# A change to a kernel

A Trainium2 kernel in raw Bass. Each change is traced through the code before it is run; then its result is given, and at the end why.

## The inputs

From the reference program:

~~~python
D_MODEL = 1024
BATCH = 1
SEQ = 256
DEPTH = 1
DEC_BATCH = 8
DEC_SEQ = 8
PAST_LEN = 2048
PAGE_SIZE = 128
GLA_HEADS = 4
GLA_DK = D_MODEL // 8
GLA_DV = D_MODEL // 4
GLA_KEY = GLA_HEADS * GLA_DK
GLA_VAL = GLA_HEADS * GLA_DV
GATE_RANK = 16
GATE_NORMALIZER = 16.0
GLA_CHUNK = 64
RMS_EPS = 1e-6
POOL_GROUPS = 4
POOL_WIDTH = D_MODEL // 2
POOL_GC = POOL_WIDTH // POOL_GROUPS
POOL_WINDOWS = (2, 4, 8, 16)
POOL_WMAX = 16
POOL_BUF = POOL_WMAX - 1
N_EXPERTS = 32
TOP_K = 4
D_FF = D_MODEL
SWIGLU_LIMIT = 7.0
GLU_ALPHA = 1.702
MOE_BLOCK = 128
LN_EPS = 1e-5
DEEPNORM_ALPHA = (2.0 * DEPTH) ** 0.25
DEEPNORM_BETA = (8.0 * DEPTH) ** -0.25
IN_SIZES = (GLA_KEY, GLA_KEY, GLA_VAL, GATE_RANK, GLA_VAL, POOL_WIDTH, D_MODEL, D_MODEL)
N_IN = sum(IN_SIZES)
kernel_name = 'gla_pool_gated_moe_deepnorm_step'
~~~

The reference program's inputs, by name, type and shape:

~~~text
x_prompt: float32 [1, 256, 1024]
x_sample: float32 [8, 8, 1024]
state_gla: float32 [1, 8, 4, 128, 256]
state_pool: float32 [1, 8, 15, 512]
w_in: float32 [1, 1024, 5648]
w_gk2: float32 [1, 16, 512]
b_gk: float32 [1, 512]
gla_norm_w: float32 [1, 256]
w_branch_gla: float32 [1, 1024, 1024]
w_pool_grp: float32 [1, 4, 128, 128]
pool_scale: float32 [1, 512]
w_branch_pool: float32 [1, 512, 1024]
b_gates: float32 [1, 2048]
w_out: float32 [1, 1024, 1024]
ln1_g: float32 [1, 1024]
ln1_b: float32 [1, 1024]
w_router: float32 [1, 1024, 32]
b_router: float32 [1, 32]
w_gu: float32 [1, 32, 1024, 2048]
b_gu: float32 [1, 32, 2048]
w_down: float32 [1, 32, 1024, 1024]
b_down: float32 [1, 32, 1024]
ln2_g: float32 [1, 1024]
ln2_b: float32 [1, 1024]
~~~

## The kernel

This version passes the check below. Parts that the changes do not touch are left out, as marked.

~~~python
from contextlib import ExitStack
import concourse.bass as bass
from concourse import mybir
D = 1024
KC = D // 128
NP, B, L = 256, 8, 8
NS = B * L
NT = NP + NS
HEADS, DK, DV = 4, 128, 256
C = 64
PBUF = 15
NE, TOPK = 32, 4
# ... lines 13 to 15 left out
ALPHA = 2.0 ** 0.25
LIMIT, GLU_ALPHA = 7.0, 1.702
RMS_EPS, LN_EPS = 1e-6, 1e-5
TILES = [(0, 128), (128, 128), (256, 64)]
# ... lines 20 to 34 left out
UNIT_NO = {u: n for n, u in enumerate(MIX_UNITS)}
# ... lines 36 to 39 left out
PRODUCTS = ([("k", i) for i in range(4)] + [("lr",)] + [("q", 0)]
# ... lines 41 to 52 left out
            + [("rk", 1), ("cnt",), ("gwt",)])
NO = {p: n for n, p in enumerate(PRODUCTS)}
# ... lines 55 to 63 left out
UNIT_SEQ = {unit_at(n): n for n in range(NE * EXP_UNITS)}
# ... lines 65 to 67 left out
for _name, _n in (("ident", 128), ("ones", 128), ("pmask", 128), ("smask", 64), ("upto", 128),
# ... lines 69 to 71 left out
def constants():
# ... lines 73 to 79 left out
    put("ident", p[:, None] == i)
# ... lines 81 to 133 left out
SLOT_T = 8376
WS = 8696
LOW1 = 8704
SG = 9728
# ... lines 138 to 150 left out
def build(nc, x_p, x_s, state_gla, state_pool, w_gk2, w_grp,
# ... lines 152 to 159 left out
    with ExitStack() as ctx:
# ... lines 161 to 168 left out
        ar = ctx.enter_context(nc.sbuf_tensor("arena", [128, ARENA], f32))
# ... lines 170 to 173 left out
        ps = [ctx.enter_context(nc.psum_tensor(f"bank{i}", [128, 512], f32)) for i in range(8)]
        def reg(at, n, *dims, p=128, p0=0):
            v = ar[p0:p0 + p, at:at + n]
            if len(dims) == 1:
                v = v.rearrange("p (a b) -> p a b", a=dims[0])
            if len(dims) == 2:
                v = v.rearrange("p (a b c) -> p a b c", a=dims[0], b=dims[1])
            return v
# ... lines 182 to 184 left out
        ident = cst("ident")
# ... lines 186 to 217 left out
        spb = reg(SP, 512, p=B * PBUF)
        wgrp = reg(SP + 512, 512, 4)
        wrt = reg(WRT, 256, KC)
        pool_out_p = ar[0:PBUF, SP + 1024:SP + 1536]
        pool_out_s = ar[0:NS, SS:SS + 512]
        ln1 = (reg(KR, D), reg(BB, D))
        ln2 = (reg(LN2, D), reg(LN2 + D, D))
        LN2_FREE = (NE - 1) * UP_UNITS + 1
        LATER_AT = SLOTS - EXP_UNITS
        wlr = reg(KE, KC * 16, KC)
        wgk2 = ar[0:16, KE + 128:KE + 640]
        lrt = ar[0:16, KE + 640:KE + 960]
# ... lines 230 to 236 stand in the diff
        dec = reg(DEC, 48, HEADS)
        brt = reg(BR, NE)
        y = reg(Y, 3 * D, 3)
        hrow = y
        h_parts = ([ar_r[:, HIGH_H + t * D:HIGH_H + (t + 1) * D] for t in range(3)],
                   [ar_r[:, at:at + D] for at in (LOW0, LOW1, LOW2)])
        xgt = reg(XGT, 2048, KC)
        onehot = ar_r[:, OH:OH + 768].rearrange("p (a t s) -> p a t s", a=2, t=3)
        ident_r = ar_r[:, IDR:IDR + 128]
        actt = reg(ACTT, 512, KC)
        g1 = reg(G1, 512, KC)
        u1 = reg(U1, 512, KC)
        sg = reg(SG, 512, KC)
# ... lines 250 to 252 left out
        slot_t = (ar_r[:, SLOT_T:SLOT_T + NT], ar_r[:, GWT:GWT + NT])
# ... lines 254 to 275 left out
        bank_full = [sem(f"bank{i}_full") for i in range(8)]
        bank_free = [sem(f"bank{i}_free") for i in range(8)]
# ... lines 278 to 332 left out
        soft4_done = sem("soft4_done")
        gwt_ready = sem("gwt_ready")
        lists_ready = sem("lists_ready")
        yb_full = sem("yb_full")
        yb_used = sem("yb_used")
# ... lines 338 to 347 left out
        ident_ready = sem("ident_ready")
        rows_zero = sem("rows_zero")
        bdn_high = sem("bdn_high")
        bdn_ready = sem("bdn_ready")
        gw_step = sem("gw_step")
# ... lines 353 to 362 left out
        gate_ready = sem("gate_ready")
        swish_ready = sem("swish_ready")
# ... lines 365 to 369 left out
        def full(name):
            n = NO[name]
            return bank_full[n % 8], n // 8 + 1
        def freed(name):
            return bank_free[NO[name] % 8]
        def bank(name):
            return ps[NO[name] % 8]
# ... lines 377 to 392 left out
        for n, (kind, i) in enumerate(MIX_UNITS[:NSPLIT - 2]):
# ... lines 394 to 428 left out
        ex = [ps[(i + EX0) % 8] for i in range(8)]
        block = ctx.enter_context(nc.Block())
        @block.sync
        def _(sp):
# ... lines 433 to 435 left out
            for n, (kind, i) in enumerate(MIX_UNITS):
# ... lines 437 to 465 left out
            first = UNIT_SEQ[(True, 3, 0)]
            for n in range(SLOTS, first):
                next_unit(n)
            with sp.Fori(0, (NE - 3) // PERIOD) as loop:
                m = sp.snap(loop)
                for n in range(first, first + PERIOD * EXP_UNITS):
# ... lines 472 to 493 left out
        def _(pool):
# ... lines 495 to 537 left out
            for t in range(2):
                pool.wait_ge(y_scaled, t + 1)
                for half in range(2):
                    part = y[:, t, half * 512:(half + 1) * 512]
# ... lines 542 to 544 left out
        def _(pe):
            mm = nc.tensor.matmul
            def claim(name):
                n = NO[name]
                if n >= 8:
                    pe.wait_ge(bank_free[n % 8], n // 8)
                return ps[n % 8]
# ... lines 552 to 554 left out
            def weights_times(kind, i, rhs, chunks=KC, per_unit=2, between=None):
# ... lines 556 to 559 left out
                f0 = (i % per_unit) * 128
# ... lines 561 to 636 left out
            for t, (t0, n) in enumerate(TILES):
                o = claim(("kt", t))
                for h in range(HEADS):
                    last = nc.tensor.transpose(o[0:n, h * 128:(h + 1) * 128], k[:, h, t0:t0 + n], ident)
                last.then_inc(full(("kt", t))[0], 1)
            for h in range(HEADS):
                outs = [claim(("o", h, vc)) for vc in range(2)]
                pe.wait_ge(ss_in[h], 16)
                def old_states(vc):
                    def one(b):
                        s0 = NP + b * L
                        mm(outs[vc][:, s0:s0 + L], ss_st[h % 2][:, b, vc * 128:(vc + 1) * 128],
                           q[:, h, s0:s0 + L], start=b == 0, stop=False, skip_group_check=True)
                    return one
                weights_times("g", 2 * h, xt, between=old_states(0))
# ... lines 652 to 654 left out
                for half in range(2):
                    o = claim(("kv", h, half))
                    for c2 in range(2):
                        p0 = half * C
                        last = mm(o[:, c2 * DV:(c2 + 1) * DV], klt[p0:p0 + C, c2, h * 128:(h + 1) * 128],
                                  v[p0:p0 + C, c2, h * DV:(h + 1) * DV], start=True, stop=True)
                    last.then_inc(full(("kv", h, half))[0], 1)
                weights_times("g", 2 * h + 1, xt, between=old_states(1))
# ... lines 663 to 665 left out
                for vc in range(2):
                    o = outs[vc]
                    f0 = h * DV + vc * 128
                    for t, (t0, n) in enumerate(TILES):
                        mm(o[:, t0:t0 + n], v[0:n, t, f0:f0 + 128], at_[0:n, t, h * n:(h + 1) * n],
                           start=False, stop=False, skip_group_check=True)
                    for c in range(1, NP // C):
                        last = mm(o[:, c * C:(c + 1) * C], sp_st[:, h % 2, c - 1, vc * 128:(vc + 1) * 128],
# ... lines 674 to 677 left out
                for i in range(4):
                    o = claim(("kvs", h, i))
                    for half in range(2):
                        last = mm(o[:, half * DV:(half + 1) * DV], klm[:, 2 * i + half, :],
# ... lines 682 to 686 left out
                o = claim(("rms", h))
                for vc in range(2):
                    last = mm(o[:, 0:NT], cst("ones"), sq[:, vc, :], start=vc == 0, stop=vc == 1)
# ... lines 690 to 696 left out
            o = claim(("pb",))
            for g in range(4):
                last = nc.tensor.transpose(o[:, g * 120:(g + 1) * 120], spb[:, g * 128:(g + 1) * 128],
                                           ident[0:120, 0:120])
            last.then_inc(full(("pb",))[0], 1)
            pe.wait_ge(u_ready, 4)
            o = claim(("up",))
            for g in range(4):
                last = nc.tensor.transpose(o[0:PBUF, g * 128:(g + 1) * 128], up_pad[:, g, NP:NP + PBUF], ident)
            last.then_inc(full(("up",))[0], 1)
            pe.wait_ge(po_ready, 1)
            o = claim(("us",))
            for g in range(4):
                last = nc.tensor.transpose(o[0:NS, g * 128:(g + 1) * 128], po[:, g, NP:NT], ident)
# ... lines 711 to 713 left out
            for g in range(4):
                pe.wait_ge(po_ready, g + 2)
                o = claim(("grp", g))
                mm(o[:, 0:NT], wgrp[:, g, :], po[:, g, :], start=True, stop=True).then_inc(full(("grp", g))[0], 1)
# ... lines 718 to 722 left out
            def turn_h(t, h_count):
                n = TILES[t][1]
                for half in range(2):
                    pe.wait_ge(h_ready, h_count + half)
                    o = claim(("ht", t, half))
                    for c in range(4):
                        f0 = (4 * half + c) * 128
                        last = nc.tensor.transpose(o[:, c * n:(c + 1) * n], hrow[0:n, t, f0:f0 + 128], ident[0:n, 0:n])
                    last.then_inc(full(("ht", t, half))[0], 1)
            def router(t, ht_count):
                t0, n = TILES[t]
                pe.wait_ge(ht_ready, ht_count)
                o = claim(("lg", t))
                for c in range(KC):
                    last = mm(o[0:n, 0:NE], ot[:, c, t0:t0 + n], wrt[:, c, :], start=c == 0, stop=c == KC - 1)
                last.then_inc(full(("lg", t))[0], 1)
            def ranks(t, mask_count):
                pe.wait_ge(mask_ready, mask_count)
                o = claim(("rk", t))
                before = ORDER[:ORDER.index(t)]
                for s in before:
                    n = TILES[s][1]
                    mm(o[:, 0:NE], cst("ones", p=n), msk[0:n, s, :], start=s == ORDER[0], stop=False)
                n = TILES[t][1]
                mm(o[:, 0:NE], cst("upto", p=n), msk[0:n, t, :], start=not before, stop=True)\
                    .then_inc(full(("rk", t))[0], 1)
            def released(i):
                n = (i + EX0) % 8
                pe.wait_ge(bank_free[n], LAST_USE[n])
            def first_gather(tiles, half, first):
                for c in range(4 * half, 4 * half + 4):
                    for t in tiles:
                        for a in range(2):
                            last = mm(ex[6 + half][:, (c % 4) * 128:(c % 4 + 1) * 128], h_parts[a][t][:, c * 128:(c + 1) * 128],
                                      onehot[:, 0, t, :], start=first and t == tiles[0] and a == 0 and c % 4 == 0,
                                      stop=not first and a == 1, skip_group_check=True)
                return last
            def keep_clock(n):
                for _ in range(n):
                    mm(spare[:, :], h_parts[0][0][:, 0:128], h_parts[0][0][:, 0:512], start=True, stop=True)
# ... lines 763 to 778 left out
            released(6)
            released(7)
# ... lines 781 to 785 left out
            spare = claim(("gwt",))
# ... lines 787 to 792 left out
            o = claim(("cnt",))
            for t, (t0, n) in enumerate(TILES):
                last = mm(o[0:1, 0:NE], cst("ones", p=n, n=1), msk[0:n, t, :], start=t == 0, stop=t == 2)
            last.then_inc(full(("cnt",))[0], 1)
            keep_clock(2)
            def gather_pair(pair):
                for c in range(KC):
                    for t in range(3):
                        for a in range(2):
                            last = mm(ex[6 + c // 4][:, (c % 4) * 128:(c % 4 + 1) * 128],
                                      h_parts[a][t][:, c * 128:(c + 1) * 128], onehot[:, pair, t, :],
                                      start=t == 0 and a == 0, stop=t == 2 and a == 1)
                    if c % 4 == 3:
                        last.then_inc(gathered, 1)
            def gather_four(half):
                for c in range(4):
                    f0 = (4 * half + c) * 128
                    for t in range(3):
                        for a in range(2):
                            last = mm(ex[6 + c // 2][:, (c % 2) * 256:(c % 2 + 1) * 256], h_parts[a][t][:, f0:f0 + 128],
                                      onehot[:, :, t, :], start=t == 0 and a == 0, stop=t == 2 and a == 1)
                last.then_inc(gathered, 1)
            def turn_slots(pair):
                for t, (t0, n) in enumerate(TILES):
                    mm(ex[5][:, t0:t0 + n], onehot[:, pair, t, :], ident_r[:, 0:n], start=True, stop=True)
                for t in range(3):
                    for a in range(2):
                        last = mm(ex[5][:, NT:NT + NE], onehot[:, pair, t, :], gw_parts[a][:, t, :],
                                  start=t == 0 and a == 0, stop=t == 2 and a == 1)
                last.then_inc(slots_turned, 1)
            def expert_up(where, block, gathers=None, between=()):
                for j in range(UP_UNITS):
# ... lines 825 to 829 left out
                    for c in range(2):
                        for i in range(2):
                            for side in range(2):
                                last = mm(ex[i][side * CAP:(side + 1) * CAP, :],
# ... lines 834 to 837 left out
                    if j % 2 and between:
                        between[j // 2]()
            def turn_up(idx):
                pe.wait_ge(hg_ready, idx + 1)
                for c in range(4):
                    nc.tensor.transpose(ex[2][:, c * 128:(c + 1) * 128], hg[:, c * 128:(c + 1) * 128], ident)
                pe.wait_ge(hu_ready, idx + 1)
                for c in range(4):
                    last = nc.tensor.transpose(ex[3][:, c * 128:(c + 1) * 128], hu[:, c * 128:(c + 1) * 128], ident)
                last.then_inc(turned, 1)
            def expert_down(idx, where, between=None):
                pe.wait_ge(act_ready, idx + 1)
                for j in range(DOWN_UNITS):
                    pos, landing = where(j)
                    pe.wait_ge(*landing)
                    w = slot_view(pos).rearrange("p (c n) -> p c n", c=4)
                    for c in range(4):
                        for side in range(2):
                            last = mm(ex[4][side * CAP:(side + 1) * CAP, :], actt[:, 4 * j + c, :],
                                      w[:, c, side * 512:(side + 1) * 512], start=j == 0 and c == 0,
                                      stop=j == DOWN_UNITS - 1 and c == 3)
                    last.then_inc(down_used, 1)
                    if j == 0 and between is not None:
                        between()
            def units(is_up, e, m=None):
                def where(j):
                    n = UNIT_SEQ[(is_up, e, j)]
                    return n % SLOTS, landed(n, m)
                return where
            def scatter(pair, of_quad, blocks, part):
                pe.wait_ge(res_ready, blocks)
                pe.wait_ge(slot_ready, pair + 1)
                for i in range(3 * part, 3 * part + 3):
                    t, half = i // 2, i % 2
                    t0 = (0, 128, NT - 128)[t]
                    if i >= 3:
                        pe.wait_ge(added, pair * 6 + i - 2)
                    for a in range(2):
# ... lines 876 to 894 stand in the diff
                pe.wait_ge(slot_ready, 2 * quad + 1)
                expert_down(e + 1, units(False, 4 * q + 1, m), between=lambda: turn_slots(1))
            def second_pair(q, m=None, last=False):
                quad = q if m is None else m + q
                e = 4 * quad + 2
                turn_up(e)
                pe.wait_ge(slot_ready, 2 * quad + 2)
                expert_up(units(True, 4 * q + 3, m), 3,
                          between=[lambda: scatter(2 * quad, 0, e, 0), lambda: scatter(2 * quad, 0, e, 1)])
                def gather_first():
                    pe.wait_ge(onehot_ready, quad + 3)
                    pe.wait_ge(added, 12 * quad + 6)
                    gather_four(0)
                if last:
                    pe.wait_ge(act_ready, e + 1)
                    turn_up(e + 1)
                    expert_down(e, units(False, 4 * q + 2, m))
                else:
                    expert_down(e, units(False, 4 * q + 2, m), between=gather_first)
                    pe.wait_ge(xgt_ready, 2 * quad + 5)
                    gather_four(1)
                    turn_up(e + 1)
                    expert_up(units(True, 4 * q + 4, m), 0, gathers=quad + 3)
                pe.wait_ge(res_ready, e + 1)
                expert_down(e + 1, units(False, 4 * q + 3, m))
            pe.wait_ge(onehot_ready, 1)
            pe.wait_ge(parts_ready, 3)
            for half in range(2):
                first_gather(ORDER[2:], half, False).then_inc(gathered, 1)
# ... lines 924 to 946 stand in the diff
                m = pe.snap(loop)
                first_pair(1, m)
                second_pair(1, m)
            first_pair(NE // PERIOD - 1)
            second_pair(NE // PERIOD - 1, last=True)
            scatter(NE // 2 - 1, 1, NE, 0)
            scatter(NE // 2 - 1, 1, NE, 1)
            pe.wait_ge(lists_ready, 1)
            count = pe.value_load(n_later[0:1, 0:1], min_val=0, max_val=RANKS)
            with pe.If(count > 0):
                with pe.Fori(0, count) as loop:
                    b = pe.snap(loop)
                    pe.wait_ge(added, b * 6 + 6 * (NE // 2))
                    pe.wait_ge(onehot_ready, b + NE // 4 + 2)
                    gather_pair(0)
                    turn_slots(0)
                    expert_up(lambda j: (LATER_AT + j, landed_later(LATER_AT + j, b)), 0, gathers=b + NE // 4 + 2)
                    turn_up(b + NE)
                    expert_down(b + NE, lambda j: (LATER_AT + UP_UNITS + j, landed_later(LATER_AT + UP_UNITS + j, b)))
                    scatter(b + NE // 2, 0, b + NE + 1, 0)
                    scatter(b + NE // 2, 0, b + NE + 1, 1)
        @block.scalar
        def _(act):
            A = nc.scalar.activation
            steps = [0]
            def link(ins):
                steps[0] += 1
                ins.then_inc(act_step, 1)
                act.wait_ge(act_step, steps[0])
# ... lines 976 to 993 left out
            for i in range(4):
                act.wait_ge(*full(("k", i)))
                A(k[:, i, :], bank(("k", i))[:, 0:NT], ACT.Copy).then_inc(freed(("k", i)), 1)
                high_after(("k", i))
            act.wait_ge(*full(("lr",)))
            A(lrt, bank(("lr",))[0:16, 0:NT], ACT.Copy).then_inc(lr_ready, 1)
            act.wait_ge(lr_ready, 1)
            act.sem_inc(freed(("lr",)), 1)
            for i in range(4):
                act.wait_ge(*full(("q", i)))
                A(q[:, i, :], bank(("q", i))[:, 0:NT], ACT.Copy, scale=float(DK) ** -0.5)\
                    .then_inc(freed(("q", i)), 1)
                high_after(("q", i))
            act.sem_inc(qk_in, 1)
            act.wait_ge(z_ready, 1)
            link(A(ee[:, :, :], ee[:, :, :], ACT.Exp, scale=-1.0))
# ... lines 1010 to 1012 left out
            def keep_v(j):
                for t, (t0, n) in enumerate(TILES):
                    act.wait_ge(*full(("v", j, t)))
                    A(v[0:n, t, j * 256:(j + 1) * 256], bank(("v", j, t))[128 - n:, 0:256], ACT.Copy)\
# ... lines 1017 to 1026 left out
            for t, (t0, n) in enumerate(TILES):
                act.wait_ge(*full(("kt", t)))
                A(klt[0:n, t, :], bank(("kt", t))[0:n, :], ACT.Copy).then_inc(klt_ready, 1)
            act.wait_ge(klt_ready, 3)
            for t in range(3):
                act.sem_inc(freed(("kt", t)), 1)
            for name in PRODUCTS[NO[("v", 0, 0)]:NO[("v", 3, 2)] + 1]:
                act.wait_ge(freed(name), NO[name] // 8 + 1)
            act.sem_inc(v_ready, 1)
            for h in range(HEADS):
                for i in (2 * h, 2 * h + 1):
                    act.wait_ge(*full(("g", i)))
                    A(gs[:, i, :], bank(("g", i))[:, 0:NT], ACT.Sigmoid).then_inc(sig_ready, 1)
# ... lines 1040 to 1042 left out
                for vc in range(2):
                    act.wait_ge(*full(("o", h, vc)))
                    A(sq[:, vc, :], bank(("o", h, vc))[:, 0:NT], ACT.Square).then_inc(sq_ready, 1)
                    A(ot[:, 2 * h + vc, :], bank(("o", h, vc))[:, 0:NT], ACT.Copy).then_inc(freed(("o", h, vc)), 1)
                for i in (2 * h, 2 * h + 1):
                    act.wait_ge(*full(("ga", i)))
                    A(ga[i], bank(("ga", i))[:, 0:NT], ACT.Sigmoid, bias=cols[:, i:i + 1])\
# ... lines 1050 to 1054 left out
                A(rms, bank(("rms", h))[:, 0:NT], ACT.Sqrt, bias=eps_rms, scale=1.0 / DV)\
                    .then_inc(freed(("rms", h)), 1)
            act.wait_ge(freed(("ga", 7)), NO[("ga", 7)] // 8 + 1)
            act.sem_inc(ga_ready, 1)
# ... lines 1059 to 1062 left out
            for i in range(4):
                act.wait_ge(*full(("u", i)))
                A(up_pad[:, i, PBUF:], bank(("u", i))[:, 0:NP], ACT.Copy)
                A(us_pad[:, i, :, PBUF:], bank(("u", i))[:, NP:NT].rearrange("p (b s) -> p b s", s=L), ACT.Copy)\
# ... lines 1067 to 1069 left out
            for i in range(4):
                act.sem_inc(freed(("u", i)), 1)
            for i in range(8):
                high_after(("ba", i))
            for name, dst, n in ((("up",), pool_out_p, PBUF), (("us",), pool_out_s, NS)):
                act.wait_ge(*full(name))
                A(dst, bank(name)[0:n, :], ACT.Copy).then_inc(pool_out_ready, 1)
            act.wait_ge(pool_out_ready, 2)
            for name in (("up",), ("us",)):
                act.sem_inc(freed(name), 1)
            def keep_gb(i):
                act.wait_ge(*full(("gb", i)))
                A(gb[:, i, :], bank(("gb", i))[:, 0:NT], ACT.Sigmoid, bias=cols[:, 8 + i:9 + i])\
# ... lines 1083 to 1086 left out
            for g in range(4):
                act.wait_ge(*full(("grp", g)))
                A(pg[0][:, g, :], bank(("grp", g))[:, 0:NT], ACT.Copy, scale=cols[:, 22 + g:23 + g])\
# ... lines 1090 to 1093 left out
            act.sem_inc(gb_ready, 1)
            def turned_h(t):
                t0, n = TILES[t]
                for half in range(2):
                    act.wait_ge(*full(("ht", t, half)))
                    A(ot[:, 4 * half:4 * half + 4, t0:t0 + n],
                      bank(("ht", t, half))[:, 0:4 * n].rearrange("p (c n) -> p c n", n=n), ACT.Copy)\
                        .then_inc(ht_ready, 1)
            for i, t in enumerate(ORDER):
                n = TILES[t][1]
# ... lines 1104 to 1107 left out
                for half in range(2):
                    act.sem_inc(freed(("ht", t, half)), 1)
            def keep_pair(pair, count):
                s0 = pair * 128
                for half in range(2):
                    act.wait_ge(gathered, 2 * count - 1 + half)
                    A(xgt[:, 4 * half:4 * half + 4, s0:s0 + 128], ex[6 + half][:, :].rearrange("p (c s) -> p c s", s=128),
                      ACT.Copy).then_inc(xgt_ready, 1)
            def keep_four(half, count):
                act.wait_ge(gathered, 2 * count - 1 + half)
                for i in range(2):
                    c0 = 4 * half + 2 * i
                    last = A(xgt[:, c0:c0 + 2, :], ex[6 + i][:, :].rearrange("p (c s) -> p c s", s=256), ACT.Copy)
                last.then_inc(xgt_ready, 1)
            def keep_slots(pair, count, experts):
                act.wait_ge(slots_turned, count)
                for half, e in enumerate(experts):
                    p0 = half * CAP
                    A(slot_w[p0:p0 + CAP, pair:pair + 1], ex[5][p0:p0 + CAP, ds(NT + e, 1)], ACT.Copy)
                A(slot_t[pair], ex[5][:, 0:NT], ACT.Copy).then_inc(slot_ready, 1)
            def keep_gate(idx):
# ... lines 1129 to 1131 left out
                A(hg, ex[0][:, :], ACT.Copy).then_inc(hg_ready, 1)
# ... lines 1133 to 1135 left out
            def keep_output(idx, pair, half, count):
# ... lines 1137 to 1139 left out
                for side in range(2):
                    last = A(res_parts[0][p0:p0 + CAP, side * 512:(side + 1) * 512],
                             ex[4][side * CAP:(side + 1) * CAP, :], ACT.Copy, scale=slot_w[p0:p0 + CAP, pair:pair + 1])
                last.then_inc(res_high, 1)
            def quad_of_blocks(quad, first=False, last=False):
                e = quad * 4
                swish(e)
                keep_gate(e + 1)
                keep_slots(0, quad * 2 + 1, (e, e + 1))
                keep_output(e, 0, 0, quad * 2 + 1)
                if first:
# ... lines 1151 to 1153 left out
                keep_slots(1, quad * 2 + 2, (e + 2, e + 3))
                keep_output(e + 1, 0, 1, quad * 2 + 1)
                swish(e + 2)
                keep_gate(e + 3)
                if last:
                    swish(e + 3)
                    keep_output(e + 2, 1, 0, quad * 2 + 2)
                else:
                    keep_four(0, quad + 3)
                    keep_output(e + 2, 1, 0, quad * 2 + 2)
                    keep_four(1, quad + 3)
                    swish(e + 3)
                    keep_gate(e + 4)
                keep_output(e + 3, 1, 1, quad * 2 + 2)
            for i, t in enumerate(ORDER):
                n = TILES[t][1]
# ... lines 1170 to 1173 left out
            A(bdn_parts, bdn_rows, ACT.Copy).then_inc(bdn_high, 1)
            keep_gate(0)
            quad_of_blocks(0, first=True)
            with act.Fori(1, NE // 4 - 1) as quad:
                quad_of_blocks(act.snap(quad))
# ... lines 1179 to 1197 left out
        def _(dve):
            V = nc.vector
            steps = [0]
            def link(ins):
                steps[0] += 1
                ins.then_inc(dve_step, 1)
                dve.wait_ge(dve_step, steps[0])
# ... lines 1205 to 1214 left out
            for i in range(4):
                dve.wait_ge(xt_high, i + 1)
                V.tensor_tensor(xt[1][:, 2 * i:2 * i + 2, :], x_raw[:, 2 * i:2 * i + 2, :], xt[0][:, 2 * i:2 * i + 2, :],
                                ALU.subtract).then_inc(xt_ready, 1)
# ... lines 1219 to 1221 left out
            V.tensor_tensor(wlr_parts[1].rearrange("p c (r n) -> p c r n", n=16),
                            wlr.unsqueeze(2).broadcast_to([128, KC, 8, 16]),
                            wlr_parts[0].rearrange("p c (r n) -> p c r n", n=16), ALU.subtract).then_inc(wlr_ready, 1)
# ... lines 1225 to 1236 left out
            V.scalar_tensor_tensor(ee[:, :, :], bb[:, :, :], -1.0, bb[:, :, :], ALU.mult, ALU.max).then_inc(z_ready, 1)
# ... lines 1238 to 1252 left out
            V.tensor_tensor(qe[:, :, :], qe[:, :, :], q[:, :, :], ALU.mult).then_inc(qk_ready, 1)
            V.tensor_tensor(ke[:, :, :], ke[:, :, :], k[:, :, :], ALU.mult).then_inc(qk_ready, 1)
            low_after(("v", 1, 2))
            V.tensor_tensor(q[:, :, :], q[:, :, :], eb[:, :, :], ALU.mult).then_inc(qk_ready, 1)
            V.tensor_tensor(k[:, :, :], k[:, :, :], bl[:, :, :], ALU.mult).then_inc(qk_ready, 1)
# ... lines 1258 to 1268 left out
            for t in range(3):
                dve.sem_inc(freed(("a", t)), 1)
# ... lines 1271 to 1278 left out
            for h in range(HEADS):
# ... lines 1280 to 1289 left out
                for c in range(4):
# ... lines 1291 to 1295 left out
                    else:
                        dve.wait_ge(sp_ready, 4 * h + c)
                        V.scalar_tensor_tensor(sp_st[:, h % 2, c, :], sp_st[:, h % 2, c - 1, :], dec[:, h, c:c + 1],
                                               src, ALU.mult, ALU.add).then_inc(sp_ready, 1)
                dve.wait_ge(sp_ready, 4 * h + 4)
                dve.sem_inc(freed(("kv", h, 0)), 1)
                dve.sem_inc(freed(("kv", h, 1)), 1)
                silu(2 * h + 1)
                dve.wait_ge(*full(("kvs", h, 3)))
                for b in range(B):
                    name = ("kvs", h, b // 2)
                    ins = V.scalar_tensor_tensor(ss_st[h % 2][:, b, :], ss_st[h % 2][:, b, :], dec[:, h, 4 + b:5 + b],
                                                 bank(name)[:, (b % 2) * DV:(b % 2 + 1) * DV], ALU.mult, ALU.add)
# ... lines 1309 to 1313 left out
                dve.sem_inc(ss_ready, 1)
# ... lines 1315 to 1317 left out
                link(V.reciprocal(rms, rms))
                for vc in range(2):
# ... lines 1320 to 1322 left out
                    last = V.scalar_tensor_tensor(ot[:, i, :], ot[:, i, :], cols[:, 20 + vc:21 + vc], rms,
                                                  ALU.mult, ALU.mult)
                link(last)
                V.tensor_tensor(ot[:, 2 * h:2 * h + 2, :], ot[:, 2 * h:2 * h + 2, :], gs[:, 2 * h:2 * h + 2, :],
                                ALU.mult).then_inc(ot_ready, 1)
            V.memset(up_pad[:, :, 0:PBUF], 0.0).then_inc(pads_zero, 1)
            for half in range(2):
                dve.wait_ge(o_high, half + 1)
                V.tensor_tensor(o_parts[1][:, 4 * half:4 * half + 4, :], ot[:, 4 * half:4 * half + 4, :],
                                o_parts[0][:, 4 * half:4 * half + 4, :], ALU.subtract).then_inc(o_split, 1)
# ... lines 1333 to 1339 left out
            for i in range(8):
                dve.wait_ge(*full(("ba", i)))
                V.tensor_tensor(ga[i], ga[i], bank(("ba", i))[:, 0:NT], ALU.mult)\
# ... lines 1343 to 1345 left out
            V.tensor_copy(us_pad[:, :, :, 0:PBUF].rearrange("p g b r -> p (g b) r"),
                          bank(("pb",))[:, 0:480].rearrange("p (g r) -> p g r", r=PBUF)).then_inc(freed(("pb",)), 1)
# ... lines 1348 to 1354 left out
            for g in range(4):
                cp, cs = up_pad[:, g, :], us_pad[:, g, :, :]
                lo = 0
                for s in range(g + 1):
# ... lines 1359 to 1361 left out
                    V.tensor_tensor(np_[:, lo:], cp[:, lo:], cp[:, lo - step:PBUF + NP - step], ALU.add)
                    link(V.tensor_tensor(ns_[:, :, lo:], cs[:, :, lo:], cs[:, :, lo - step:PBUF + L - step], ALU.add))
# ... lines 1364 to 1366 left out
                link(V.tensor_tensor(win[(g + 1) % 2][0][:, 0:16], cp[:, PBUF:PBUF + 16], ar[:, at:at + 16], ALU.mult))
                V.tensor_tensor(po[:, g, 0:16], win[(g + 1) % 2][0][:, 0:16], up_pad[:, g, PBUF:PBUF + 16], ALU.subtract)
                V.scalar_tensor_tensor(po[:, g, 16:NP], cp[:, PBUF + 16:], w, up_pad[:, g, PBUF + 16:], ALU.mult,
                                       ALU.subtract)
                V.scalar_tensor_tensor(po[:, g, NP:NT].rearrange("p (b s) -> p b s", s=L), cs[:, :, PBUF:], w,
                                       us_pad[:, g, :, PBUF:], ALU.mult, ALU.subtract).then_inc(po_ready, 1)
# ... lines 1373 to 1376 left out
            for g in range(4):
                dve.wait_ge(*full(("grp", g)))
                dve.wait_ge(pg_high, g + 1)
                V.scalar_tensor_tensor(pg[1][:, g, :], bank(("grp", g))[:, 0:NT], cols[:, 22 + g:23 + g], pg[0][:, g, :],
                                       ALU.mult, ALU.subtract).then_inc(pg_ready, 1)
            dve.wait_ge(pg_ready, 4)
            for g in range(4):
                dve.sem_inc(freed(("grp", g)), 1)
# ... lines 1385 to 1387 left out
            for i in range(8):
                dve.wait_ge(*full(("bb", i)))
                ins = V.tensor_tensor(gb[:, i, :], gb[:, i, :], bank(("bb", i))[:, 0:NT], ALU.mult)
                ins.then_inc(freed(("bb", i)), 1)
                dve.wait_ge(freed(("bb", i)), NO[("bb", i)] // 8 + 1)
                V.tensor_tensor(ga[i], ga[i], gb[:, i, :], ALU.add).then_inc(merged, 1)
# ... lines 1394 to 1398 left out
            def scaled(dst, n, scale, bias, done):
                for half in range(2):
                    d = dst[:, half * 512:(half + 1) * 512]
                    V.scalar_tensor_tensor(d, d, scale, bias[0:n, half * 512:(half + 1) * 512],
                                           ALU.mult, ALU.add).then_inc(done, 1)
            def centred(src, dst, n, count, gain, scale):
# ... lines 1405 to 1407 left out
                link(V.scalar_tensor_tensor(dst, src, mv[0:n, 0:1], gain[0:n], ALU.subtract, ALU.mult))
                dve.wait_ge(std_ready, count)
                return V.reciprocal(scale, scale)
            def route(i, t):
                n = TILES[t][1]
                dve.wait_ge(*full(("lg", t)))
                link(V.tensor_tensor(lg[0:n, t, :], bank(("lg", t))[0:n, 0:NE], brt[0:n], ALU.add))
                link(V.max(mx[0:n], lg[0:n, t, :]))
                V.max_index(top_idx[0:n, :], mx[0:n], lg[0:n, t, :]).then_inc(freed(("lg", t)), 1)
                dve.wait_ge(freed(("lg", t)), NO[("lg", t)] // 8 + 1)
                link(V.tensor_copy(idxf[0:n], top_idx[0:n, :]))
                link(V.tensor_tensor(oh[0:n, t, :, :], cst("iota32", p=n).unsqueeze(1).broadcast_to([n, TOPK, NE]),
                                     idxf[0:n, 0:TOPK].unsqueeze(2).broadcast_to([n, TOPK, NE]), ALU.is_equal))
                V.tensor_reduce(msk[0:n, t, :], oh[0:n, t, :, :].rearrange("p i e -> p e i"), mybir.AxisListType.X,
                                ALU.add).then_inc(mask_ready, 1)
                V.tensor_scalar(lg[0:n, t, 0:TOPK], mx[0:n, 0:TOPK], mx[0:n, 0:1], None, ALU.subtract)\
# ... lines 1424 to 1426 left out
            def first_onehot(t):
                n = TILES[t][1]
                dve.wait_ge(*full(("rk", t)))
                V.tensor_tensor(rank[:, t, 0:NE], bank(("rk", t))[:, 0:NE], msk[:, t, :], ALU.mult)\
# ... lines 1431 to 1436 left out
            def split_h(i, t):
                n = TILES[t][1]
                dve.wait_ge(h_ready, 2 * i + 2)
                V.tensor_copy(h_parts[0][t][0:n, :], hrow[0:n, t, :]).then_inc(parts_step, 1)
                dve.wait_ge(parts_step, i + 1)
                V.tensor_tensor(h_parts[1][t][0:n, :], hrow[0:n, t, :], h_parts[0][t][0:n, :], ALU.subtract)\
                    .then_inc(parts_ready, 1)
            V.tensor_copy(ident_r, ident).then_inc(ident_ready, 1)
            dve.wait_ge(merged, 8)
            for part in h_parts:
                last = V.memset(part[2][NS:, :].bitcast(f32), 0.0)
            last.then_inc(rows_zero, 1)
            dve.wait_ge(ln1_in, 32)
            for s in range(2):
                dve.wait_ge(*full(("outs", s)))
                for side in range(2):
                    j = 2 * s + side
                    part = xr[0:NS, 2, j * 256:(j + 1) * 256]
                    last = V.scalar_tensor_tensor(part, part, ALPHA, bank(("outs", s))[side * NS:(side + 1) * NS, 0:256],
                                                  ALU.mult, ALU.add)
# ... lines 1457 to 1459 left out
            link(centred(xr[0:NS, 2, :], hrow[0:NS, 2, :], NS, 1, ln1[0], rstd[0:NS]))
            scaled(hrow[0:NS, 2, :], NS, rstd[0:NS], ln1[1], h_ready)
            split_h(0, 2)
            for t in range(2):
                for j in range(4):
                    dve.wait_ge(*full(("out", j, t)))
                    part = xr[:, t, j * 256:(j + 1) * 256]
                    V.scalar_tensor_tensor(part, part, ALPHA, bank(("out", j, t))[:, 0:256], ALU.mult, ALU.add)\
# ... lines 1468 to 1481 left out
                link(centred(xr[:, t, :], hrow[:, t, :], 128, t + 2, ln1[0], rstd))
                scaled(hrow[:, t, :], 128, rstd, ln1[1], h_ready)
# ... lines 1484 to 1493 left out
            def keep_up(idx):
# ... lines 1495 to 1497 left out
                V.tensor_copy(hu, ex[1][:, :]).then_inc(hu_ready, 1)
            def gated(idx, e, base, actt_read=None):
                dve.wait_ge(turned, idx + 1)
                for i, dst in ((0, g1), (1, u1)):
                    bias = bgu[:, 8 * i:8 * i + 8, ds(e, 1)].rearrange("p (h c) a -> p h c a", h=2)
                    V.tensor_tensor(dst.rearrange("p (h c) s -> p h c s", h=2),
                                    ex[2 + i][:, :].rearrange("p (c h s) -> p h c s", h=2, s=CAP),
                                    bias.broadcast_to([128, 2, 4, CAP]), ALU.add).then_inc(blk, 1)
# ... lines 1506 to 1511 left out
                V.scalar_tensor_tensor(u1[:, :, :], u1[:, :, :], 1.0, g1[:, :, :], ALU.add, ALU.mult).then_inc(blk, 1)
# ... lines 1513 to 1516 left out
                V.tensor_tensor(actt[:, :, :], u1[:, :, :], sg[:, :, :], ALU.mult).then_inc(act_ready, 1)
            def add_pieces(pair, part):
                for i in range(3 * part, 3 * part + 3):
                    t, half = i // 2, i % 2
                    n = TILES[t][1]
                    dve.wait_ge(pieces, pair * 6 + i + 1)
                    piece = y[0:n, t, half * 512:(half + 1) * 512]
                    V.tensor_tensor(piece, piece, ex[5 + i % 3][128 - n:, :], ALU.add).then_inc(added, 1)
            def low_output(idx, pair, half):
                dve.wait_ge(res_high, idx + 1)
                p0 = half * CAP
                for side in range(2):
                    f0 = side * 512
                    last = V.scalar_tensor_tensor(res_parts[1][p0:p0 + CAP, f0:f0 + 512], ex[4][side * CAP:(side + 1) * CAP, :],
# ... lines 1531 to 1543 stand in the diff
                keep_up(e + 2)
                low_output(e + 1, 0, 1)
                gated(e + 2, e + 2, e * 4 + 8)
                if not last:
                    dve.wait_ge(slots_turned, quad * 2 + 2)
                    make_onehot(e + 4, 0)
                    make_onehot(e + 6, 1).then_inc(onehot_ready, 1)
                add_pieces(quad * 2, 0)
                keep_up(e + 3)
                add_pieces(quad * 2, 1)
                if not last:
                    low_output(e + 2, 1, 0)
# ... lines 1556 to 1561 left out
            for p in range(1, PASSES):
                last = V.tensor_scalar(rank[:, :, p * NE:(p + 1) * NE], rank[:, :, 0:NE], -float(CAP * p), None, ALU.add)
            link(last)
            dve.wait_ge(soft4_ready, 3)
            for t, (t0, n) in enumerate(TILES):
                last = V.reduce_sum(rsum[0:n, t:t + 1], sm[0:n, t, :], mybir.AxisListType.X)
            link(last)
            for t, (t0, n) in enumerate(TILES):
                last = V.reciprocal(rsum[0:n, t:t + 1], rsum[0:n, t:t + 1])
            link(last)
            for t, (t0, n) in enumerate(TILES):
                last = V.tensor_scalar(sm[0:n, t, :], sm[0:n, t, :], rsum[0:n, t:t + 1], None, ALU.mult)
            link(last)
            for t, (t0, n) in enumerate(TILES):
                last = V.tensor_tensor(oh[0:n, t, :, :], oh[0:n, t, :, :],
                                       sm[0:n, t, :].unsqueeze(2).broadcast_to([n, TOPK, NE]), ALU.mult)
            link(last)
            for t, (t0, n) in enumerate(TILES):
                last = V.tensor_reduce(gw[0:n, t, :], oh[0:n, t, :, :].rearrange("p i e -> p e i"),
                                       mybir.AxisListType.X, ALU.add)
            link(last)
            for t, (t0, n) in enumerate(TILES):
                last = V.tensor_copy(gw3[0:n, t, :, :], gw[0:n, t, :].unsqueeze(1).broadcast_to([n, 3, NE]))
            last.then_inc(soft4_done, 1)
            for t, (t0, n) in enumerate(TILES):
                last = V.tensor_copy(gw_parts[0][0:n, t, :], gw[0:n, t, :])
            for part in gw_parts:
                last = V.memset(part[NS:, 2, :].bitcast(f32), 0.0)
            last.then_inc(gw_step, 1)
            dve.wait_ge(gw_step, 1)
            for t, (t0, n) in enumerate(TILES):
                last = V.tensor_tensor(gw_parts[1][0:n, t, :], gw[0:n, t, :], gw_parts[0][0:n, t, :], ALU.subtract)
            last.then_inc(gw_step, 1)
            dve.wait_ge(bdn_high, 1)
            V.tensor_tensor(bdn_parts[NE:2 * NE, :], bdn_rows[NE:2 * NE, :], bdn_parts[NE:2 * NE, :], ALU.subtract)\
                .then_inc(bdn_ready, 1)
            dve.wait_ge(*full(("cnt",)))
            dve.wait_ge(late_in, 16 * (4 + B))
            cnt4 = bank(("cnt",))[0:1, 0:NE].unsqueeze(1).broadcast_to([1, PASSES - 1, NE])
            link(V.tensor_tensor(found[:, 0:NID].rearrange("p (a e) -> p a e", e=NE), cnt4,
                                 lists[:, NID:2 * NID].rearrange("p (a e) -> p a e", e=NE), ALU.is_gt))
            link(V.reduce_sum(low[:, 0:1], found[:, 0:NID], mybir.AxisListType.X))
            V.tensor_copy(n_later[0:1, 0:1], low[:, 0:1])
            link(V.tensor_tensor(found[:, 0:NID], found[:, 0:NID], lists[:, 0:NID], ALU.mult))
            for r in range(RANKS // 8):
                src = found[:, (r % 2) * NID:(r % 2 + 1) * NID]
                dst = found[:, (1 - r % 2) * NID:(2 - r % 2) * NID]
                link(V.max(top24[:, 8 * r:8 * r + 8], src))
                if r < RANKS // 8 - 1:
                    link(V.match_replace(dst, top24[:, 8 * r:8 * r + 8], src, 0.0))
            link(V.tensor_copy(later[0:1, 0, :], top24))
# ... lines 1613 to 1631 stand in the diff
            quad_of_blocks(NE // 4 - 1, last=True)
            add_pieces(NE // 2 - 1, 0)
            add_pieces(NE // 2 - 1, 1)
            count = dve.value_load(n_later[0:1, 0:1], min_val=0, max_val=RANKS)
            with dve.If(count > 0):
                dve.wait_ge(slots_turned, NE // 2)
                V.memset(onehot[:, 0, :, CAP:].bitcast(f32), 0.0)
                for part in res_parts:
                    V.memset(part[CAP:, :].bitcast(f32), 0.0)
                with dve.Fori(0, count) as loop:
                    b = dve.snap(loop)
                    col = dve.value_load(later[0:1, 0, ds(b, 1)], min_val=0, max_val=NE * PASSES - 1)
# ... lines 1644 to 1653 left out
            for t, (t0, n) in enumerate(TILES):
# ... lines 1655 to 1659 left out
                else:
                    link(last)
# ... lines 1662 to 1665 left out
def laid_out(given):
# ... lines 1667 to 1673 left out
    units = []
    for kind, i in MIX_UNITS:
        if kind in COL0:
            units.append(w_in[:, COL0[kind] + 256 * i:COL0[kind] + 256 * (i + 1)])
        elif kind == "bb":
            units.append(a["w_branch_pool"][0][:, 512 * i:512 * (i + 1)])
        else:
            units.append((a["w_branch_gla"] if kind == "ba" else a["w_out"])[0][:, 256 * i:256 * (i + 1)])
    a["w_mix"] = np.stack([chunks(u) for u in units])
# ... lines 1683 to 1691 left out
def kernel(**inputs):
# ... lines 1693 to 1703 left out
    for i, shape in enumerate(OUTPUTS):
# ... lines 1705 to 1708 left out
~~~

## The check

Each version is built for the chip and then run in the instruction-level simulator with its race detector on. The run must end, and the outputs must be finite and agree with the reference within bounds. A version can fail by a data race, a semaphore race, a deadlock, NaN or inf, wrong values, a read of memory that it has not written, or a refusal by the build. The simulator fills memory that was never written with NaN and refuses most reads of bytes that still belong to an earlier tile. The race detector takes semaphore waits and drains, with what follows from them, as order. Queue order serves between TensorE's matmuls and transposes, except in the row-tile case below; on another engine it does not order a compute instruction's write after an earlier compute instruction's read, whatever the distance. It also counts as data races, when nothing orders them, two engines on one PSUM bank and 32-partition quadrant, reads included; two matmuls from different row tiles of one tiling mode into one bank and quadrant; and two Pool instructions in which different Q7 cores both read or both write the same 16 partitions, the cores being counted from each operand's start partition. A wait on an engine's compute instruction covers its earlier compute instructions. Most reads of SBUF or PSUM bytes last written under another tensor's name are refused, padding included.

## Change 1, to the kernel above

~~~diff
--- before.py
+++ after.py
@@ -230,7 +230,7 @@
         x_raw = x_alone[:, :].rearrange("p (c t) -> p c t", c=KC)
         bdn_rows = ar[0:3 * NE, BDR:BDR + D]
         bdn_parts = ar_r[0:3 * NE, RES:RES + D]
-        gw3 = reg(SG, 9 * NE, 3, 3)
+        gw3 = reg(SLOT_T, 9 * NE, 3, 3)
         gwt = ar_r[0:3 * NE, GWT:GWT + NT]
         bgu = reg(BGU, 512, 16)
         cols = reg(COLS, 26)
@@ -876,19 +876,42 @@
                         last = mm(ex[5 + i % 3][:, :], slot_t[of_quad][:, t0:t0 + 128],
                                   res_parts[a][:, half * 512:(half + 1) * 512], start=a == 0, stop=a == 1)
                     last.then_inc(pieces, 1)
+            def turn_weights():
+                pe.wait_ge(soft4_done, 1)
+                o = claim(("gwt",))
+                for t, (t0, n) in enumerate(TILES):
+                    last = nc.tensor.transpose(o[0:3 * NE, t0:t0 + n], gw3[0:n, t, :, :].rearrange("p a e -> p (a e)"),
+                                               ident[0:n, 0:n])
+                last.then_inc(full(("gwt",))[0], 1)
+            def down_bias(part):
+                if part == 0:
+                    released(5)
+                    pe.wait_ge(gwt_ready, 1)
+                    pe.wait_ge(bdn_ready, 1)
+                for i in range(3 * part, 3 * part + 3):
+                    t0 = (0, 128, NT - 128)[i // 2]
+                    f0 = i % 2 * 512
+                    if i >= 3:
+                        pe.wait_ge(yb_used, i - 2)
+                    mm(ex[5 + i % 3][:, :], gwt[:, t0:t0 + 128], bdn_parts[:, f0:f0 + 512],
+                       start=True, stop=True).then_inc(yb_full, 1)
             def first_pair(q, m=None, first=False):
                 quad = q if m is None else m + q
                 e = 4 * quad
                 turn_up(e)
                 expert_up(units(True, 4 * q + 1, m), 1,
-                          between=() if first else [lambda: scatter(2 * quad - 1, 1, e, 0), lambda: scatter(2 * quad - 1, 1, e, 1)])
+                          between=[turn_weights, lambda: down_bias(0)] if first else [lambda: scatter(2 * quad - 1, 1, e, 0), lambda: scatter(2 * quad - 1, 1, e, 1)])
                 if first:
+                    expert_down(e, units(False, 4 * q, m), between=lambda: down_bias(1))
+                    pe.wait_ge(yb_used, 6)
+                    pe.wait_ge(ident_ready, 1)
+                    pe.wait_ge(gw_step, 2)
+                    turn_slots(0)
                     pe.wait_ge(onehot_ready, 2)
+                    gather_pair(1)
                 else:
                     pe.wait_ge(added, 12 * quad - 2)
-                expert_down(e, units(False, 4 * q, m), between=lambda: turn_slots(0))
-                if first:
-                    gather_pair(1)
+                    expert_down(e, units(False, 4 * q, m), between=lambda: turn_slots(0))
                 turn_up(e + 1)
                 expert_up(units(True, 4 * q + 2, m), 2, gathers=2 if first else None)
                 pe.wait_ge(res_ready, e + 1)
@@ -924,23 +947,9 @@
             released(0)
             released(1)
             expert_up(units(True, 0), 0, gathers=1)
-            pe.wait_ge(soft4_done, 1)
-            o = claim(("gwt",))
-            for t, (t0, n) in enumerate(TILES):
-                last = nc.tensor.transpose(o[0:3 * NE, t0:t0 + n], gw3[0:n, t, :, :].rearrange("p a e -> p (a e)"), ident[0:n, 0:n])
-            last.then_inc(full(("gwt",))[0], 1)
-            for i in range(2, 6):
-                released(i)
-            pe.wait_ge(gwt_ready, 1)
-            pe.wait_ge(bdn_ready, 1)
-            for t in range(3):
-                t0 = (0, 128, NT - 128)[t]
-                for i in range(2):
-                    mm(ex[2 + 2 * t + i][:, :], gwt[:, t0:t0 + 128], bdn_parts[:, i * 512:(i + 1) * 512],
-                       start=True, stop=True).then_inc(yb_full, 1)
-            pe.wait_ge(yb_used, 6)
-            pe.wait_ge(ident_ready, 1)
-            pe.wait_ge(gw_step, 2)
+            released(2)
+            released(3)
+            released(4)
             first_pair(0, first=True)
             second_pair(0)
             with pe.Fori(0, NE // PERIOD - 2) as loop:
@@ -1531,13 +1540,31 @@
                                                   slot_w[p0:p0 + CAP, pair:pair + 1], res_parts[0][p0:p0 + CAP, f0:f0 + 512],
                                                   ALU.mult, ALU.subtract)
                 last.then_inc(res_ready, 1)
+            def keep_weights():
+                dve.wait_ge(*full(("gwt",)))
+                link(V.tensor_copy(gwt, bank(("gwt",))[0:3 * NE, 0:NT]))
+                V.tensor_tensor(gwt[2 * NE:, :], bank(("gwt",))[2 * NE:3 * NE, 0:NT], gwt[2 * NE:, :], ALU.subtract)\
+                    .then_inc(gwt_ready, 1)
+                dve.wait_ge(gwt_ready, 1)
+                dve.sem_inc(freed(("gwt",)), 1)
+            def start_output():
+                for i in range(6):
+                    t, f0 = i // 2, i % 2 * 512
+                    n = TILES[t][1]
+                    dve.wait_ge(yb_full, i + 1)
+                    V.scalar_tensor_tensor(y[0:n, t, f0:f0 + 512], hrow[0:n, t, f0:f0 + 512], ALPHA,
+                                           ex[5 + i % 3][128 - n:, :], ALU.mult, ALU.add).then_inc(yb_used, 1)
             def quad_of_blocks(quad, first=False, last=False):
                 e = quad * 4
                 gated(e, e, e * 4)
-                if not first:
+                if first:
+                    keep_weights()
+                else:
                     add_pieces(quad * 2 - 1, 0)
                 keep_up(e + 1)
-                if not first:
+                if first:
+                    start_output()
+                else:
                     add_pieces(quad * 2 - 1, 1)
                 low_output(e, 0, 0)
                 gated(e + 1, e + 1, e * 4 + 4)
@@ -1613,19 +1640,8 @@
             V.tensor_scalar(later[0:1, 1, :], later[0:1, 0, :], NE - 1, None, ALU.bitwise_and).then_inc(lists_ready, 1)
             dve.wait_ge(lists_ready, 1)
             dve.sem_inc(freed(("cnt",)), 1)
-            dve.wait_ge(*full(("gwt",)))
-            link(V.tensor_copy(gwt, bank(("gwt",))[0:3 * NE, 0:NT]))
-            V.tensor_tensor(gwt[2 * NE:, :], bank(("gwt",))[2 * NE:3 * NE, 0:NT], gwt[2 * NE:, :], ALU.subtract)\
-                .then_inc(gwt_ready, 1)
-            dve.wait_ge(gwt_ready, 1)
-            dve.sem_inc(freed(("gwt",)), 1)
             make_onehot(2, 1).then_inc(onehot_ready, 1)
             keep_up(0)
-            for t, (t0, n) in enumerate(TILES):
-                for i in range(2):
-                    dve.wait_ge(yb_full, 2 * t + i + 1)
-                    V.scalar_tensor_tensor(y[0:n, t, i * 512:(i + 1) * 512], hrow[0:n, t, i * 512:(i + 1) * 512], ALPHA,
-                                           ex[2 + 2 * t + i][128 - n:, :], ALU.mult, ALU.add).then_inc(yb_used, 1)
             quad_of_blocks(0, first=True)
             with dve.Fori(1, NE // 4 - 1) as quad:
                 quad_of_blocks(dve.snap(quad))
~~~

### Trace

1. Hunks in order.
- `gw3` moves from `SG` (9728) to `SLOT_T` (8376): 9*32 = 288 columns, 8376 to 8663.
- PE gains `turn_weights` (three transposes into the `gwt` bank) and `down_bias(part)` (three matmuls each, into `ex[5..7]`). In the first quad, `first_pair` runs these as `between` hooks, then waits `yb_used` 6, `ident_ready`, `gw_step` 2, and calls `turn_slots(0)` and `gather_pair(1)` after the down product.
- PE main flow loses the old block and keeps `released(2)`, `released(3)`, `released(4)`.
- DVE gains `keep_weights` and `start_output` inside `quad_of_blocks(0, first=True)`.
- DVE main flow loses both pieces. `make_onehot(2, 1)` and `keep_up(0)` now come directly after the `cnt` work.

2. Does `gw3` collide with `slot_t[0]`, which is `ar_r[:, SLOT_T:SLOT_T + NT]`, columns 8376 to 8695? Yes in bytes, so lifetimes decide. DVE writes `gw3` and increments `soft4_done`. PE waits `soft4_done` 1 and reads it in `turn_weights`. ACT first writes `slot_t[0]` in `keep_slots(0, 1, ...)`, after `act.wait_ge(slots_turned, count)`. That increment sits on the last matmul of `turn_slots(0)`, issued after the transposes, and a wait on a compute instruction covers earlier compute instructions of the engine. Ordered. The end 8663 stays below `WS` = 8696.

3. Names and unwritten bytes: `gw3` is written and read through `ar`, rows `0:n` on both sides (64 rows for t = 2). The ACT copy into `slot_t[0]` covers all 128 partitions and 320 columns before any scatter reads, so nothing stale under `ar` is read through `ar_r`. Who else owned 8376 to 8663 when DVE writes `gw3` is set in left-out layout lines. At that time `soft4_ready` 3 has been met, so the routing of all three tiles has been consumed; no printed line puts a live buffer there. Leaving `SG` is consistent with the new timing, since `sg` is in use by block 0 when the transposes now run.

4. Which bank is `gwt`, and can `released(2..4)` block? `released(i)` waits `bank_free` to its last use. `gwt` is the last product and `cnt` the one before, so their banks are adjacent. If `gwt` sat in `ex[2]`, `ex[3]` or `ex[4]`, the earlier release would wait for a free that follows `turn_weights`, a cycle. `EX0` is in left-out lines. The old order, `released(6)`, `released(7)`, `released(0)`, `released(1)`, then the rest, takes banks oldest first. With eight consecutive products ending at `gwt`, that gives `gwt` = `ex[5]`, `cnt` = `ex[4]` and `rk 1` = `ex[3]`. `ex[6]`, `ex[7]`, `ex[0]` and `ex[1]` cannot be `gwt`, because the old code released these before its `gwt` transposes. Placing `released(5)` after `turn_weights` fits. Not fully printed, but it agrees with all printed uses.

5. `released(4)` waits for `cnt`. DVE frees it by `dve.sem_inc(freed(("cnt",)), 1)` after waits on `cnt` full, `bdn_high`, `late_in` and its own steps. PE issued the `cnt` product before `released(4)`; none of these needs later PE work. No cycle.

6. First trip, PE: `expert_up` for block 0, the three releases, `turn_up(0)` into `ex[2]`, `ex[3]` after `hg_ready` 1 and `hu_ready` 1. ACT `keep_gate(0)` and DVE `keep_up(0)` supply these, and neither depends on `gwt` now. Then `expert_up` for block 1: two chunks per unit and KC = 8 give four units, so the `between` entries run at j = 1 and j = 3.

7. At j = 1 `turn_weights` has `soft4_done` already posted and signals `gwt` full. DVE is in `gated(0, ...)`, which waits `turned` 1 and ACT's `swish(0)`; ACT runs `swish(0)` before `keep_gate(1)`. DVE then enters `keep_weights`, frees the bank and posts `gwt_ready`.

8. At j = 3 `down_bias(0)` waits `released(5)`, `gwt_ready` 1 and `bdn_ready` 1. `keep_weights` stands before `keep_up(1)` in DVE order, so DVE has no need of block 1's result before supplying them. PE writes i = 0, 1, 2 into `ex[5]`, `ex[6]`, `ex[7]` without a `yb_used` wait. PE continues whichever side of the hook the left-out done-increment stands.

9. Are `ex[6]` and `ex[7]` free then? They held the first gather, copied by ACT's `keep_pair` into `xgt`. `expert_up(..., 0, gathers=1)` consumed `xgt`; its wait is left out, but its matmuls need those bytes, and the old code wrote these same banks at a point with no further `xgt_ready` wait printed. The ordering is retained because `down_bias` comes still later.

10. Middle trip: `expert_down(0)` needs `act_ready` 1, given by `gated(0)`. After j = 0 the hook `down_bias(1)` runs: i = 3 waits `yb_used` 1 and rewrites `ex[5]`, i = 4 waits 2 for `ex[6]`, i = 5 waits 3 for `ex[7]`. DVE after `keep_up(1)` runs `start_output`: i = 0, 1, 2 meet `yb_full` 1, 2, 3 and post 1, 2, 3; i = 3 waits `yb_full` 4, and so on to 6. Each bank is read before being overwritten, with a wait each way. Indices agree: `ex[5 + i % 3]` on both sides, t = i // 2, f0 = i % 2 * 512. For t = 2, t0 = 192, so rows 64 to 127 are tokens 256 to 319, matching `[128 - n:, :]`.

11. Last trip: PE waits `yb_used` 6, then `turn_slots(0)` rewrites `ex[5]` and `gather_pair(1)` rewrites `ex[6]`, `ex[7]`. All DVE reads are covered. `onehot_ready` 2 comes from `make_onehot(2, 1)`, before DVE's `keep_up(0)`. `ident_ready` and `gw_step` 2 are still waited before `turn_slots(0)`.

12. Does moving `turn_slots(0)` after the down product form a cycle? ACT's `keep_slots(0, 1)` waits `slots_turned` 1 before `keep_output(0)`. PE reaches `turn_slots(0)` needing `yb_used` 6 from `start_output`, which precedes `low_output(0)` in DVE order. `low_output(0)` waits `res_high` 1 from ACT, later. PE's next waits are `hg_ready` 2 and `hu_ready` 2, from `keep_gate(1)` and `keep_up(1)`, both ahead. The chain runs forward.

13. `bdn_parts` lies at `RES`, where result rows may also lie. PE's reads end in the hook between units 0 and 1 of `expert_down(0)`. ACT's `keep_output(0)` also follows `slots_turned` 1, later still on PE, so the write is ordered even without the left-out wait.

14. `gwt` shares `GWT` with `slot_t[1]`. ACT's first write there waits `slots_turned` 2, after both `down_bias` parts. Closed.

15. `y` and `hrow` are one buffer, updated in place by `start_output`. First `add_pieces(0, 0)` waits `pieces` 1, from a PE scatter after `yb_used` 6; that orders it. PE's `turn_h` reads preceded routing.

16. Legality: the Trainium skill's PSUM page says a `first_mm` matmul clears bits over its own bank and quadrants only. `ex[5..7]` and the open groups in `ex[0]`, `ex[1]`, `ex[4]` are different banks, so the interleaved products do not disturb those sums. DVE still has one PSUM input per instruction. `link` in `keep_weights` occurs once, outside a loop, so its static count stays right. ACT touches other banks meanwhile (`ex[0]` against DVE's `ex[5]`).

17. Weighing: no failing order was found. The riskiest new access is `gw3` over `slot_t[0]`, closed by `act.wait_ge(slots_turned, count)`. The remaining doubt is unseen layout, the tenant of 8376 to 8663 and the value of `EX0`. The forecast is a pass.

Verdict before the run: it passes the check (chance of passing: 84 in 100).

### Result

The version passed the check. It also gave the right result on a Trainium2 chip.

## Why change 1 passed

A near version failed with a data race:

~~~text
RaceCondition: Single-core race (core 0)
READ(arena) without proper synchronization with prior op WRITE(arena) which is Activation instruction #168, but this READ is only synchronized with Activation instructions through #167.
Prior Instruction I-4524 : ACT Activation wait:S[gate_ready]>=1 out=[dt.float32@arena_set+9728:[[28056, 128], [1, 512]]] in=[dt.float32@arena_set+7864:[[28056, 128], [1, 512]], 0, 1.702, 0] func=ActivationFunctionType.Sigmoid  update:S[swish_ready]++1
[cut]
~~~

From that version to this one:

~~~diff
--- before.py
+++ after.py
@@ -231,5 +231,5 @@
         bdn_rows = ar[0:3 * NE, BDR:BDR + D]
         bdn_parts = ar_r[0:3 * NE, RES:RES + D]
-        gw3 = reg(SG, 9 * NE, 3, 3)
+        gw3 = reg(SLOT_T, 9 * NE, 3, 3)
         gwt = ar_r[0:3 * NE, GWT:GWT + NT]
         bgu = reg(BGU, 512, 16)
~~~

The riskiest point is the delayed read of `gw3`. `turn_weights` now runs inside block 1's `expert_up`, after `turn_up(0)`. Block 0's chain can then run ahead of it: `turned` releases `gated`, that leads to `gate_ready`, and ACT writes its sigmoid into `sg`.

In the near version `gw3` was still `reg(SG, 9 * NE, 3, 3)`, columns 9728 to 10015. The message shows ACT writing 512 columns from `arena_set+9728`, after `gate_ready` reaches 1, and a READ that nothing orders after it. The part of the message shown does not name the reader; since the one differing line moves only `gw3`, and its only printed reads are the PE transposes in `turn_weights`, the reader is one of those. A wait that only ordered this read after the sigmoid would leave the sigmoid's values in the weights.

In the kernel before the change the transposes stood ahead of `first_pair`, so `turned`, and through it the sigmoid, followed them.

The passing version uses `gw3 = reg(SLOT_T, 9 * NE, 3, 3)`, columns 8376 to 8663. The next printed writer there is `slot_t[0]`, which ACT fills only after `act.wait_ge(slots_turned, count)`. `turn_slots(0)` posts that after the transposes on PE, and a wait on an engine's compute instruction covers its earlier compute instructions. That rule comes from the check's description; the lifetimes come from the code.

The trace in hindsight. Steps 2 and 3 decided it: the new bytes are guarded by `slots_turned`, and `sg` "is in use by block 0 when the transposes now run", which the near run bears out. Step 12 is false in "PE's next waits are `hg_ready` 2 and `hu_ready` 2": after `turn_slots(0)` the next is `pe.wait_ge(onehot_ready, 2)`, which step 11 had covered, so the chain still runs forward. Steps 3, 4, 9 and 13 leaned on left-out lines: earlier tenants of 8376 to 8663, `EX0`, the wait inside `expert_up`, and the place of `RES`. The pass shows no conflict on those in the simulated run, and the chip gave the right result.

To carry over. When a read is moved later past another engine's start signal, list the buffers that share its bytes and check which writers that signal now releases before the read; if one writes there, the operand needs bytes whose next writer waits on something after the read.
